# A change to a kernel

A Trainium2 kernel in raw Bass. Each change is traced through the code before it is run; then its result is given, and at the end why.

## The inputs

From the reference program:

~~~python
D_MODEL = 1024
BATCH = 1
SEQ = 256
DEPTH = 2
N_META = 16
N_HEADS = 16
N_KV_HEADS = 4
HEAD_DIM = 64
GROUP = N_HEADS // N_KV_HEADS
WINDOW = 128
BLOCK = 128
ATTN_SCALE = 1.0 / math.sqrt(HEAD_DIM)
Q_DIM = N_HEADS * HEAD_DIM
KV_DIM = N_KV_HEADS * HEAD_DIM
QKV_DIM = Q_DIM + 2 * KV_DIM
NEG_INF = -1e30
NUM_BUCKETS = 32
MAX_EXACT = NUM_BUCKETS // 2
MAX_DISTANCE = 128
RWKV_HEAD = 64
RWKV_HEADS = D_MODEL // RWKV_HEAD
D_DECAY_LORA = 64
D_AAA_LORA = 64
D_GATE_LORA = 160
GN_EPS = 64e-5
D_FF = int(round(8 * D_MODEL / 3 / 256)) * 256
N_EXPERTS = 8
TOP_K = 2
D_FF_EXPERT = 7 * D_MODEL // 2
ALPHA = (2 * DEPTH) ** 0.25
BETA = (8 * DEPTH) ** -0.25
LN_EPS = 1e-5
N_ATTN = (DEPTH + 1) // 2
N_RWKV = DEPTH // 2
kernel_name = "hybrid_swa_sink_rwkv7_moe_deepnorm"
~~~

The reference program's inputs, by name, type and shape:

~~~text
x: float32 [1, 256, 1024]
meta_tokens: float32 [16, 1024]
rel_bias: float32 [32, 16]
ln_mix_g: float32 [2, 1024]
ln_mix_b: float32 [2, 1024]
ln_ffn_g: float32 [2, 1024]
ln_ffn_b: float32 [2, 1024]
attn_w_qkv: float32 [1, 1024, 1536]
attn_b_qkv: float32 [1, 1536]
attn_sinks: float32 [1, 16]
attn_w_o: float32 [1, 1024, 1024]
rwkv_mu: float32 [1, 6, 1024]
rwkv_w0: float32 [1, 1024]
rwkv_w1: float32 [1, 1024, 64]
rwkv_w2: float32 [1, 64, 1024]
rwkv_a0: float32 [1, 1024]
rwkv_a1: float32 [1, 1024, 64]
rwkv_a2: float32 [1, 64, 1024]
rwkv_g1: float32 [1, 1024, 160]
rwkv_g2: float32 [1, 160, 1024]
rwkv_k_k: float32 [1, 1024]
rwkv_k_a: float32 [1, 1024]
rwkv_r_k: float32 [1, 16, 64]
rwkv_w_rkv: float32 [1, 3, 1024, 1024]
rwkv_lnx_g: float32 [1, 1024]
rwkv_lnx_b: float32 [1, 1024]
rwkv_w_o: float32 [1, 1024, 1024]
ffn_w_gu: float32 [1, 1024, 5632]
ffn_w_down: float32 [1, 2816, 1024]
moe_router: float32 [1, 1024, 8]
moe_w_gu: float32 [1, 8, 1024, 7168]
moe_w_down: float32 [1, 8, 3584, 1024]
~~~

## The kernel

This version passes the check below. Parts that the changes do not touch are left out, as marked.

~~~python
from contextlib import ExitStack
import numpy as np
import concourse.bass as bass
from concourse import mybir
from concourse.alu_op_type import AluOpType as ALU
F32, I32 = mybir.dt.float32, mybir.dt.int32
F32R = mybir.dt.float32r
ACT = mybir.ActivationFunctionType
AX = mybir.AxisListType
P = 128
D = 1024
KC = D // P
N_META, SEQ = 16, 256
T = N_META + SEQ
HEADS, KV_HEADS, HD = 16, 4, 64
# ... lines 16 to 19 left out
LN_EPS, GN_EPS = 1e-5, 64e-5
# ... lines 21 to 42 left out
CH = 64
N_CH = 1 + SEQ // CH
START = [0] + [N_META + CH * i for i in range(SEQ // CH)]
TEXT = slice(N_META, T)
LEVELS = [2, 4, 8, 16, 32]
# ... lines 48 to 95 left out
PRE = {n: i + 1 for i, n in enumerate(["omk", "restart", "starts", "scan0", "scan1", "a_em", "em_omk", "k_em",
# ... lines 97 to 106 left out
OUT_PIECE = D // QUADS
BIG = 2 * QUADS * PIECE
PH = KC // 2
BIG_GU = 2 * GROUPS * PH
BIG_EXPERT = BIG_GU + D_FFE * D // P // BIG
# ... lines 112 to 124 left out
def gn_scaled(k):
    return GN_ROOT + (1 if k == 0 else 2 * k)
def gn_out(k):
    return GN_ROOT + (2 * k + 3 if k < KC - 1 else 2 * KC)
# ... lines 129 to 135 stand in the diff
MASKS = ["low2", "low2T", "upper_eq", "upper"] + [f"off{b}" for b in LEVELS] + ["eye64"]
def build(nc, A, OUT):
    ctx = ExitStack()
    with ctx:
# ... lines 140 to 145 left out
        with nc.sbuf_tensor("z", [P, KC, T], F32) as z, nc.sbuf_tensor("sq", [P, KC, T], F32) as sq:
            pass
        z_r, sq_r = sb("z_rounded", [P, KC, T], F32R), sb("sq_rounded", [P, KC, T], F32R)
        rstd = sb("rstd", [P, T])
        eye = sb("eye", [P, P])
        ones_d = sb("ones_d", [P, P])
        same_head = sb("same_head", [P, P])
# ... lines 153 to 156 left out
        with nc.sbuf_tensor("arena", [P, ARENA], F32) as arena, nc.sbuf_tensor("spare", [P, SPARE], F32) as spare:
# ... lines 158 to 163 left out
        PS = ctx.enter_context(nc.psum_tensor("PS", [P, 8, 512], F32))
        scratch = nc.dram_tensor("bias_lines", (HEADS, 2 * LINE), F32, kind="Internal").ap()
        def carve(start, *shape, memory=arena):
            n = int(np.prod(shape))
            assert start + n <= memory.shape[1], (start, shape)
            v = memory[:, start:start + n]
            if len(shape) == 1:
                return v
# ... lines 172 to 183 stand in the diff
            return vec[:, VCOL[name]:VCOL[name] + KC].unsqueeze(2).broadcast_to([P, KC, n])
        qx = carve(0, KC, T)
        kx = carve(2176, 2, T + 1)
# ... lines 187 to 189 left out
        bias = carve(4196, HEADS * KN_ALL)
# ... lines 191 to 196 left out
        rbias = carve(20132, HEADS)
        bv = carve(20148, 256)
        sinks = carve(20404, HEADS)
# ... lines 200 to 203 left out
        def bias_of(t):
            n = Q_TILES[t][2] + 1
            s = HEADS * KN_AT[t]
            return bias[:, s:s + HEADS * n].rearrange("p (h k) -> p h k", h=HEADS)
# ... lines 208 to 215 left out
        r_ = carve(0, KC, T)
# ... lines 217 to 223 left out
        mix_w, mix_a, mix_g = carve(0, KC, T), carve(2176, KC, T), carve(4352, KC, T)
        lora1 = carve(12928, KC, 288)
        g2 = carve(17408, 2, D)
        w2a2 = carve(19584, D)
        hidden = carve(6528, 3, T)
        mix = [carve(OV, KC, T), carve(0, KC, T), carve(OV, KC, T)]
# ... lines 230 to 237 stand in the diff
        em = cum
        slot = [carve(OV + 512 * i, KC, CH) for i in range(7)]
        um, otm, xm, sam, st, *vnat = slot
        pair = [carve(OV + 512 * (7 + 2 * i), 2, KC, CH) for i in range(6)]
        b_ra, k_ra, bk_nat = pair[0:2], pair[2:4], pair[4:6]
        gated_y = carve(6528, KC, T)
# ... lines 244 to 247 left out
        t_both = [carve(OV + 512 * (19 + 2 * i), 2, KC, CH) for i in range(2)]
        tm, ttm = [t[:, 0] for t in t_both], [t[:, 1] for t in t_both]
        otm = [otm, carve(OV + 512 * 23, KC, CH)]
        x_all = sb("x_all", [P, KC, EXPERTS * CAP])
        hid_T = sb("hid_T", [P, GROUPS, BLOCKS, PIECE])
        hn_hi = sb("hn_hi", [P, TT, D], F32R)
        hn_lo = sb("hn_lo", [P, TT, D], F32R)
        ROWS_AT = KC * EXPERTS * CAP + GROUPS * BLOCKS * PIECE
        WORK_AT = ROWS_AT + 2 * TT * D
# ... lines 257 to 263 left out
        def next_of(*shape):
            taken[0] += int(np.prod(shape))
            return carve(taken[0] - int(np.prod(shape)), *shape, memory=experts)
        hid = next_of(BLOCKS, PIECE)
        y_rows = next_of(D)
# ... lines 269 to 273 left out
        before = next_of(EXPERTS, EXPERTS)
# ... lines 275 to 333 left out
        ln_pe = [sem(f"ln{i}_sums") for i in range(4)]
        ln_dve = [sem(f"ln{i}_vector_steps") for i in range(4)]
        ln_act = [sem(f"ln{i}_scalar_steps") for i in range(4)]
        mixed, xx_steps = sem("mixed"), sem("shift_steps")
        rkv_kept = sem("rkv_kept")
        l1_ps, l1_kept = sem("lora_in_psum"), sem("lora_kept")
# ... lines 340 to 346 left out
        gn_dve, gn_act, gn_pe = sem("gn_vector_steps"), sem("gn_scalar_steps"), sem("gn_sums")
# ... lines 348 to 361 left out
        def _(sp):
# ... lines 363 to 417 left out
            for k in range(0, KC, 2):
                sp.wait_ge(ln_act[3], LN_READY + k + 1)
# ... lines 420 to 422 left out
        def _(pool):
            pool.dma_start(bv[0:1, :], A["b_v"]).then_inc(s_bv, 16)
            pool.dma_start(sinks[:, :], A["sinks"].broadcast_to([P, HEADS])).then_inc(s_sinks, 16)
# ... lines 426 to 444 left out
            pool.dma_start(ones_d[:, :], A["squares"][:, P:2 * P]).then_inc(s_const, 16)
            pool.dma_start(same_head[:, :], A["squares"][:, 2 * P:3 * P]).then_inc(s_const, 16)
            pool.dma_start(mean_head[:, :], A["squares"][:, 3 * P:4 * P]).then_inc(s_const, 16)
            pool.dma_start(masks[:, :, :], A["masks"]).then_inc(s_const, 16)
            pool.dma_start(to_head[:, :, :], A["to_head"]).then_inc(s_const, 16)
            pool.dma_start(from_head[:, :, :], A["from_head"]).then_inc(s_const, 16)
# ... lines 451 to 464 left out
            def sum_front(l):
                cols = columns_of(l)
# ... lines 467 to 476 left out
            pool.dma_start(lora1[:, :, :], A["lora1"]).then_inc(s_lora1, 16)
# ... lines 478 to 484 left out
            for part, c, *level in order:
# ... lines 486 to 500 left out
                elif part == "level":
                    for g in range(2):
# ... lines 503 to 505 left out
                        pool.tensor_tensor(out=otm[len(levels_done) % 2][at], in0=ltm[q][at],
                                           in1=mask(f"off{LEVELS[level[0]]}"), op=ALU.mult).then_inc(c_pool, 1)
                    levels_done.append((c, level[0]))
                elif part == "x" and c:
                    at = (slice(None), slice(None), slice(START[c], START[c] + n))
                    pool.tensor_tensor(out=z[at], in0=r_[at], in1=k_[at], op=ALU.mult).then_inc(rk_steps, 1)
                    pool.wait_ge(rk_steps, c)
                    pool.tensor_tensor(out=z[at], in0=z[at], in1=v_all("r_k", n), op=ALU.mult).then_inc(rk_set, 1)
            for m in range(KC):
                pool.wait_ge(gn_dve, GN_NORMED + m)
# ... lines 516 to 524 left out
        def _(pe):
# ... lines 526 to 542 left out
            def linear(base, outs, chunks, x_hi, x_lo, ready, kept=None, before_out=0, cols=slice(0, T)):
                for n in range(base, base + outs * chunks // TILES):
# ... lines 545 to 547 left out
                    def before(i):
                        _, m, k = tiles[i]
                        if k == 0 and m == 2 and base == SL_DN:
                            pe.wait_ge(gu_free, FT + 2)
                        if k == 0 and kept is not None and m + before_out >= 8:
                            pe.wait_ge(kept, m + before_out - 7)
                        if m == 0:
# ... lines 555 to 565 stand in the diff
                    if l == 0:
                        mm.then_inc(gu_free, 2)
                    for k in range(FRONT, KC):
                        pe.wait_ge(zsum[l], k + 1)
                        mm = pe.matmul(PS[:, 0, cols], ones_d[:, :], z[:, k, cols], start=False, stop=k == KC - 1)
# ... lines 571 to 580 stand in the diff
                pe.matmul(PS[0:HEADS, i, 0:n], rbias[0:33, :], onehot[0:33, 512 * i:512 * i + n],
                          start=True, stop=True).then_inc(s_line_ps, 1)
            for i in range(3):
                pe.matmul(PS[:, 7, 0:256], onehot[0:33, 0:P], onehot[0:33, 0:256], start=True, stop=True)
# ... lines 585 to 715 left out
            pe.wait_ge(gu_free, FT + 1)
            linear(SL_DN, 8, FT, lambda k: dh_hi[:, k, :], lambda k: dh_lo[:, k, :], (dense_split, lambda k: k + 1))
            layer_norm(1)
# ... lines 719 to 733 stand in the diff
                if i >= 8:
                    x = ITEMS[i - 8][0] == "g"
                    pe.wait_ge(g_kept if x else l2_kept,
                               len([0 for y in ITEMS[:i - 7] if (y[0] == "g") == x]))
            pe.wait_ge(s_lora2, 32)
            pe.wait_ge(l1_kept, 2)
            for i, (name, m) in enumerate(ITEMS):
                at = slice(P * m, P * (m + 1))
                if name == "g" and m % 4 == 0:
                    for j in range(4):
                        bank_free(i + j)
                        pe.matmul(PS[:, (i + j) % 8, 0:T], g2[:, 0, P * (m + j):P * (m + j + 1)], hidden[:, 1, :],
                                  start=True, stop=False)
                    for j in range(4):
                        pe.matmul(PS[:, (i + j) % 8, 0:T], g2[32 * j:32 * j + 32, 1, P * (m + j):P * (m + j + 1)],
                                  hidden[32 * j:32 * j + 32, 2, :], start=False, stop=True).then_inc(l2_ps, 1)
                elif name == "w":
                    bank_free(i)
                    bank_free(i + 1)
                    for p in range(2):
                        pe.matmul(PS[:, (i + p) % 8, 0:T], w2a2[64 * p:64 * p + 64, at],
                                  hidden[64 * p:64 * p + 64, 0, :], start=True, stop=True).then_inc(l2_ps, 1)
            def head_rows_of_k():
# ... lines 757 to 772 stand in the diff
                for n in range(SL_RKV + 4 * i, SL_RKV + 4 * (i + 1)):
                    base = SL_RKV + 4 * i
                    def before(t):
# ... lines 776 to 789 left out
                    cols = TEXT if i == 2 else slice(0, T)
                    products(n, n % 2, P, [(t, mix_hi[i][:, k, cols], mix_lo[i][:, k, cols],
                                            PS[:, R_BANK[m] if i == 2 else m, cols], k == 0, k == KC - 1)
# ... lines 793 to 798 left out
            def group_norm():
                pe.wait_ge(c_dve, len(DV))
                for m in range(KC):
                    pe.wait_ge(c_act, AV["y", N_CH - 1, 0, m // 4])
# ... lines 803 to 814 stand in the diff
                    for i, (lhsT, rhs) in enumerate(pairs):
                        for p in range(2):
                            mm = pe.matmul(PS[64 * p:64 * p + n_out, b + g, at:at + width],
# ... lines 818 to 821 left out
            def rows_of(x, c):
                return lambda m, p: x[64 * p:64 * p + 64, m, START[c]:START[c] + CH]
            def by_token(x, c, width):
                return lambda m, p: x[64 * p:64 * p + tokens_of(c), m, 0:width]
            def with_r_kk(x, c, g, b):
                n = tokens_of(c)
                for m in range(4 * g, 4 * g + 4):
                    out = PS[:, b + g, 2 * CH * (m % 4):2 * CH * (m % 4 + 1)].rearrange("p (k t) -> p k t", k=2)
                    for p in range(2):
                        mm = pe.matmul(out[64 * p:64 * p + CH, :, 0:n], rows_of(x, c)(m, p),
# ... lines 832 to 834 left out
            def transposed(g, b, col, x, n):
                for m in range(4 * g, 4 * g + 4):
                    for p in range(2):
                        mm = pe.matmul(PS[64 * p:64 * p + CH, b + g, col + CH * (m % 4):col + CH * (m % 4 + 1)],
                                       x(m, p), masks[64 * p:64 * p + 64, MASKS.index("eye64"), :],
# ... lines 840 to 850 left out
            for part, c, *level in order:
# ... lines 852 to 888 left out
                elif part == "x":
# ... lines 890 to 892 left out
                    for g in range(2):
# ... lines 894 to 897 left out
                        per_head(g, 4, n, CH, *pairs)
                elif part == "sa":
                    for g in range(2):
                        dv(g, "xm", c)
                        dv(g, "t+", c, last)
                        per_head(g, 6, n, CH, (by_token(ttm[q], c, n), by_token(xm, c, CH)))
                elif part == "y":
                    pairs = [(by_token(sam, c, CH), by_token(mrb[q], c, n)),
                             (by_token(vnat[q], c, CH), by_token(mrk[q], c, n))]
                    if c:
                        pairs.append((state, by_feature(r_, c)))
# ... lines 909 to 913 left out
                elif part[:-1] == "bonus":
# ... lines 915 to 921 left out
                    for m in range(4):
                        mm = pe.matmul(PS[:, m, TEXT], same_head[:, :], z[:, 4 * i + m, TEXT], start=True, stop=True)
                    mm.then_inc(c_pe, 1)
                else:
                    for g in range(2):
# ... lines 927 to 933 stand in the diff
            def tokens_at(t):
                return slice(N_META + P * t, N_META + P * (t + 1))
            def tokens_to_rows(t, ks=range(KC)):
# ... lines 937 to 942 left out
            for k in range(KC):
                pe.wait_ge(ln_act[2], LN_READY + k)
                mm = pe.matmul(PS[0:EXPERTS, 6, TEXT], router[:, k, :], h[:, k, TEXT], start=k == 0, stop=k == KC - 1)
# ... lines 946 to 1001 left out
            def scatter(q, e, part):
                pe.wait_ge(yn_split, 2 * q + (part + 1))
                bank = 4 + 2 * part
# ... lines 1005 to 1014 left out
            def expert(o, q, e):
# ... lines 1016 to 1022 left out
                def gate_or_up(i, w):
                    phase, bank = i // PH, 3 * (i // PH % 2)
# ... lines 1025 to 1075 left out
            sums_of_last_norm(4 * EXPERTS - 3).then_inc(ln_pe[3], 1)
# ... lines 1077 to 1089 left out
        def _(act):
            def round_slab(n):
# ... lines 1092 to 1095 left out
                act.activation(w_hi[:, n % 2, :], ring[:, n % SLOTS, :], ACT.Copy).then_inc(hi_set, 1)
            def round_quarter(n, i):
# ... lines 1098 to 1101 left out
                act.activation(quarter(w_hi[:, n % 2, :], i), quarter(ring[:, n % SLOTS, :], i), ACT.Copy)\
                   .then_inc(hi_set if i == 3 else part_hi, 1)
            def layer_norm(l):
                cols = columns_of(l)
                for k in range(KC):
# ... lines 1107 to 1113 stand in the diff
                        act.activation(h_hi[:, k, :], z[:, k, :], ACT.Identity, bias=v_of(f"b{l}", k))\
                           .then_inc(h_hi_set, 1)
                for k in range(KC):
                    act.wait_ge(ln_dve[l], 11 + k)
                    act.activation(h[:, k, cols], z[:, k, cols], ACT.Identity, bias=v_of(f"b{l}", k))\
                       .then_inc(ln_act[l], 1)
            act.wait_ge(s_h0, 16)
            for k in range(KC):
                if k == 4:
                    act.wait_ge(s_h0_rest, 16)
                act.activation(sq_r[:, k, :], h[:, k, :], ACT.Copy).then_inc(h_hi_set, 1)
            for i in range(4):
                act.wait_ge(loaded[0] if i == 3 else first_part[i], 16)
                act.activation(quarter(w_hi[:, 0, :], i), quarter(ring[:, 0, :], i), ACT.Copy)\
# ... lines 1128 to 1132 left out
            for j in range(2):
                act.activation(kx[:, j, 1:T + 1], PS[:, j, 0:T], ACT.Identity, bias=v_of("b_k", j)).then_inc(qkv_kept, 1)
            act.wait_ge(qkv_kept, 2)
            act.wait_ge(s_ones, 2)
            act.activation(kx_last[:, :, 0:17], kx[:, :, 0:17], ACT.Copy).then_inc(qkv_kept, 1)
            act.activation(kx_last[:, :, 17:KN_MAX], kx[:, :, 65:T + 1], ACT.Copy).then_inc(qkv_kept, 1)
            round_slab(SL_Q + 1)
            act.wait_ge(slab_used, SL_V + 1)
            for t in range(3):
                n = min(P, T - P * t)
                act.activation(vn[0:n, t, :] if t < 2 else v_tail[0:n, :], PS[0:n, 2 + t, 0:256], ACT.Copy)\
# ... lines 1144 to 1156 left out
            def keep_out(w):
# ... lines 1158 to 1160 left out
                act.activation(o_hi[:, m:m + 2, q0:q0 + qn],
                               PS[:, 4 + w % 2, 0:2 * qn].rearrange("p (m q) -> p m q", m=2), ACT.Copy).then_inc(o_kept, 1)
# ... lines 1163 to 1191 left out
            def round_hidden(f):
                act.wait_ge(gu_free, f + 3)
                act.activation(dh_hi[:, f, :], dh[:, f % 2, :], ACT.Copy).then_inc(dense_hi, 1)
            for f in range(FT):
# ... lines 1196 to 1199 left out
                act.activation(sg[:, :], PS[:, 2 * (f % 2), 0:T], ACT.Sigmoid).then_inc(dense_sig, 1)
# ... lines 1201 to 1205 left out
            layer_norm(1)
            def round_mix(i, ks):
                for k in ks:
# ... lines 1209 to 1219 stand in the diff
                act.wait_ge(l2_ps, i + 1)
                out, bias = (cum, "w0") if name == "w" else (a_, "a0")
                act.activation(out[:, m, :], PS[:, i % 8, 0:T], ACT.Sigmoid, bias=v_of(bias, m)).then_inc(l2_kept, 1)
                if name == "a":
                    round_mix(0, [m])
            for j in range(12):
# ... lines 1226 to 1228 left out
                if j < 8:
                    act.wait_ge(slab_used, n + 1)
                    for m in (2 * j % 8, 2 * j % 8 + 1):
                        act.activation((v_, k_)[j // 4][:, m, :], PS[:, m, 0:T], ACT.Copy).then_inc(rkv_kept, 1)
# ... lines 1233 to 1242 left out
                if j in (6, 7):
                    act.wait_ge(mixed, 48)
                    act.wait_ge(rkv_kept, 8 + 4 * (j - 5))
                    for k in range(4 * (j - 6), 4 * (j - 5)):
                        a = act.activation(z[:, k, :], k_[:, k, :], ACT.Square, scale=v_of("k_k", k))
                    a.then_inc(pre_act, 1)
                if j == 7:
                    for k in range(KC):
                        a = act.activation(kk[:, k, :], k_[:, k, :], ACT.Copy, scale=v_of("k_k", k))
                    a.then_inc(pre_act, 1)
                if j == 8:
                    act.wait_ge(pre_dve, PRE["sums"])
                    act.activation(rstd[0:HEADS, :], rstd[0:HEADS, :], ACT.Sqrt).then_inc(pre_act, 1)
            order, PT, DV, AV, PV = recurrence_order()
            kept = 0
            for part, c, *level in order:
# ... lines 1259 to 1267 left out
                for g in range(2):
# ... lines 1269 to 1275 left out
                    elif part == "y":
                        out, rows = r_[:, heads, start:start + n], rows[:, :, 0:n]
                    else:
                        out = (xm if part == "x" else sam)[:, heads, :]
                    act.activation(out, rows, ACT.Copy).then_inc(c_act, 1)
# ... lines 1281 to 1284 left out
                        round_quarter(SL_O2, j)
            assert kept == len(AV)
            for m in range(KC):
# ... lines 1288 to 1294 stand in the diff
                act.activation(out_hi[:, k, TEXT], r_[:, k, TEXT], ACT.Copy).then_inc(out_hi_set, 1)
            for n in range(SL_O2 + 2, SL_MOE):
                round_slab(n)
            layer_norm(2)
            def round_rows(o):
                for t in range(TT):
                    act.wait_ge(hn_ps, TT * o + (t + 1))
                    act.activation(hn_hi[:, t, :].rearrange("p (b c) -> p b c", b=2), PS[:, 2 * t:2 * t + 2, :],
                                   ACT.Copy).then_inc(hn_hi_set, 1)
            def keep_gathered(o):
                for j in range(0, JOBS, 2):
                    half, k = divmod(j, KC)
                    act.wait_ge(x_ps, JOBS * o + (j + 1))
                    act.activation(x_all[:, k, HALF * half:HALF * (half + 1)], PS[:, X_BANK[j % 8], 0:HALF],
                                   ACT.Copy).then_inc(x_kept_a, 1)
            def expert(o, q, e):
                if e:
                    round_out(q - 1, e - 1)
                else:
                    act.wait_ge(put_ps, o + 1)
                    for c in range(2):
                        act.activation(put[0:CAP, 4 * c:4 * c + 4, :].rearrange("p (b e) t -> p b (e t)", b=2),
                                       PS[0:CAP, 4 + 2 * c:6 + 2 * c, :], ACT.Copy).then_inc(put_kept, 1)
                for g in range(GROUPS):
# ... lines 1319 to 1321 left out
                    act.activation(hid, PS[:, 0:BLOCKS, 0:PIECE], ACT.Sigmoid).then_inc(gated, 1)
            def round_out(q, e):
                act.wait_ge(big_used, BIG_EXPERT * q + BIG_EXPERT)
                for j in (0, 2):
                    for b in range(BLOCKS):
                        a = act.activation(*moved(j, b), ACT.Copy)
                    a.then_inc(y_moved_a, 1)
                gate = slot_gate[0:CAP, e:e + 1]
                for i in range(2):
# ... lines 1331 to 1333 left out
                    act.activation(yn_hi[0:CAP, at], y_rows[0:CAP, at], ACT.Copy, scale=gate).then_inc(yn_rounded, 1)
            round_rows(0)
            act.activation(z[:, :, TEXT], h[:, :, TEXT], ACT.Copy, scale=ALPHA).then_inc(zsum[3], 1)
# ... lines 1337 to 1354 left out
        def _(dve):
            class Steps:
                def __init__(self, s, n=0):
                    self.s, self.n = s, n
                def step(self, ins):
                    self.n = self.n + 1
                    ins.then_inc(self.s, 1)
                    dve.wait_ge(self.s, self.n)
                def mark(self, ins):
                    self.n = self.n + 1
                    ins.then_inc(self.s, 1)
            tt = lambda o, a, b, op=ALU.mult: dve.tensor_tensor(out=o, in0=a, in1=b, op=op)
# ... lines 1367 to 1375 left out
            def residual(l, base, chunks, cols=slice(0, T), first_bank=0):
                slabs = KC * chunks // TILES
                for n in range(slabs):
                    dve.wait_ge(slab_used, base + n + 1)
                    for m in range(KC):
                        if (chunks * (m + 1) - 1) // TILES == n:
                            dve.scalar_tensor_tensor(out=z[:, m, cols], in0=h[:, m, cols], scalar=ALPHA,
                                                     in1=PS[:, (m + first_bank) % 8, cols],
                                                     op0=ALU.mult, op1=ALU.add).then_inc(zsum[l], 1)
                    if base + n + 2 < SL_MOE and n < slabs - 1:
                        split_slab(base + n + 2)
            def layer_norm(l):
                s = Steps(ln_dve[l])
                dve.wait_ge(ln_pe[l], 1)
                dve.wait_ge(zsum[l], 8 if l < 3 else 4 * EXPERTS + 1)
                cols = columns_of(l)
# ... lines 1392 to 1403 stand in the diff
                    split_normed(KC - 1)
                    split_slab(SL_GU + 1)
            def split_normed(k):
                dve.wait_ge(h_hi_set, KC + k + 1)
                dve.wait_ge(ln_dve[0], 11 + k)
                dve.scalar_tensor_tensor(out=h_lo[:, k, :], in0=z[:, k, :], scalar=v_of("b0", k),
                                         in1=h_hi[:, k, :].bitcast(F32), op0=ALU.add, op1=ALU.subtract).then_inc(h_split, 1)
            for i in range(3):
                n = min(512, 2 * LINE - 512 * i)
                dve.wait_ge(s_line_ps, i + 1)
                dve.tensor_copy(line[0:HEADS, 512 * i:512 * i + n], PS[0:HEADS, i, 0:n]).then_inc(s_line, 1)
# ... lines 1415 to 1419 left out
            def biased(u):
# ... lines 1421 to 1427 left out
                sc.step(dve.scalar_tensor_tensor(
                    out=pr[0:qn, u % 4, :, 0:kn + 1],
                    in0=PS[0:qn, 0:2, 0:kn + 1], scalar=-HD ** -0.5, in1=bias_of(t)[0:qn, 2 * m:2 * m + 2, :], op0=ALU.mult, op1=ALU.subtract))
                sc.mark(dve.tensor_reduce(out=mn[0:qn, u % 4, :], in_=pr[0:qn, u % 4, :, 0:kn + 1], axis=AX.X, op=ALU.min))
# ... lines 1432 to 1476 left out
            dve.wait_ge(ln_act[0], LN_READY + 7)
# ... lines 1478 to 1480 left out
            def shift(k):
                dve.wait_ge(ln_act[1], LN_READY + k)
                tt(z[:, k, 1:T], h[:, k, 0:T - 1], h[:, k, 1:T], ALU.subtract)
                s.mark(dve.tensor_scalar(z[:, k, 0:1], h[:, k, 0:1], -1.0, None, ALU.mult))
            def mixture(out, name, k):
                dve.scalar_tensor_tensor(out=out[:, k, :], in0=z[:, k, :], scalar=v_of(name, k),
                                         in1=h[:, k, :], op0=ALU.mult, op1=ALU.add).then_inc(mixed, 1)
# ... lines 1488 to 1519 left out
            def keep_r(m):
                dve.wait_ge(pre_act, PRE_A["e1"])
                dve.memset(r_[:, m, 0:N_META], 0.0)
                tt(r_[:, m, TEXT], PS[:, R_BANK[m], TEXT], e1[:, m, TEXT]).then_inc(r_kept, 1)
            pre("omk", dve.tensor_scalar(omk, vec[:, VCOL["k_a"]:VCOL["k_a"] + KC], -1.0, 1.0, ALU.mult, ALU.add))
# ... lines 1525 to 1596 left out
            gn = Steps(gn_dve)
# ... lines 1598 to 1602 left out
            def step(ins):
                ins.then_inc(c_dve, 1)
                steps.append(ins)
# ... lines 1606 to 1611 left out
            for part, c, *level in order:
# ... lines 1613 to 1626 left out
                if part == "first":
                    at = MASKS.index("upper_eq")
                    wide = [P, 2, KC // 2, n]
                    for x, out, b in (("b_ra", b_ra[q], 0), ("k_ra", k_ra[q], 2)):
                        for g in range(2):
                            dve.wait_ge(c_pe, PT[x, c, 0, g])
                            begin()
                            step(tt(out[:, :, 4 * g:4 * g + 4, 0:n],
# ... lines 1635 to 1637 left out
                    both(None, tm[q], tm[q], mask("eye64", n), ALU.add)
                    for g in range(2):
                        begin()
                        step(dve.tensor_copy(vnat[q][:, 4 * g:4 * g + 4, :],
                                             PS[:, g, 256:512].rearrange("p (m t) -> p m t", m=4)))
                elif part == "level":
                    kinds = slice(0, 2) if i < len(levels_of(c)) - 1 else slice(1, 2)
                    for g in range(2):
# ... lines 1646 to 1648 left out
                        step(tt(t, t, PS[:, 2 + g, :].rearrange("p (k m t) -> p k m t", k=2, m=4)[:, kinds, :, 0:n],
                                ALU.add))
# ... lines 1651 to 1653 left out
                elif part[:-1] == "bonus":
# ... lines 1655 to 1657 left out
                    step(tt(z[:, 4 * i:4 * i + 4, TEXT], PS[:, 0:4, TEXT], v_[:, 4 * i:4 * i + 4, TEXT]))
                    gated_bonus(i)
                elif part == "s":
                    both("s", st, st, 6, ALU.add, width=CH)
                    both(None, st, st, wc[:, :, c:c + 1].broadcast_to([P, KC, CH]), width=CH)
            assert len(steps) == len(DV)
            for m in range(KC):
# ... lines 1665 to 1679 stand in the diff
                left(out_lo[:, k, TEXT], r_[:, k, TEXT], out_hi[:, k, TEXT], out_hi_set, k + 1, out_split)
            scale(0)
            for k in range(KC):
                if k + 1 < KC:
                    scale(k + 1)
                dve.wait_ge(gn_dve, gn_scaled(k))
                gn.mark(tt(r_[:, k, TEXT], r_[:, k, TEXT], z[:, k, TEXT], ALU.add))
                assert gn.n == gn_out(k)
# ... lines 1688 to 1691 left out
            residual(2, SL_O2, KC, TEXT)
# ... lines 1693 to 1696 left out
            s.mark(dve.tensor_copy(logits_T, PS[0:EXPERTS, 6, TEXT]))
            assert s.n == RT_LOGITS
            dve.wait_ge(rt_pe, 2)
            s.step(dve.tensor_copy(lg[:, :, :], PS[:, 6, 0:TT * EXPERTS].rearrange("p (t e) -> p t e", t=TT)))
            four = [P, TT, EXPERTS, EXPERTS]
            other, own = lg[:, :, :].unsqueeze(2).broadcast_to(four), lg[:, :, :].unsqueeze(3).broadcast_to(four)
            s.step(tt(cmp_b[:, :, :, :], other, own, ALU.is_equal))
            s.step(tt(cmp_b[:, :, :, :], cmp_b[:, :, :, :], before[:, :, :].unsqueeze(1).broadcast_to(four)))
            s.step(tt(cmp_a[:, :, :, :], other, own, ALU.is_gt))
            s.step(tt(cmp_a[:, :, :, :], cmp_a[:, :, :, :], cmp_b[:, :, :, :], ALU.add))
            s.step(dve.tensor_reduce(out=sel[:, :, :], in_=cmp_a[:, :, :, :], axis=AX.X, op=ALU.add))
            s.step(dve.tensor_scalar(sel[:, :, :], sel[:, :, :], 2.0, None, ALU.is_lt))
            assert s.n == RT_SEL
            two = [P, TT, EXPERTS]
            s.step(dve.tensor_reduce(out=top[:, :], in_=lg[:, :, :], axis=AX.X, op=ALU.max))
# ... lines 1712 to 1768 left out
            def add_out(q, part):
                dve.wait_ge(scattered, 2 * q + (part + 1))
                for i in range(2):
                    m = 4 * part + 2 * i
                    at = z[:, m:m + 2, N_META:T]
                    tt(at, at, PS[:, 4 + 2 * part + i, :].rearrange("p (m t) -> p m t", m=2), ALU.add).then_inc(zsum[3], 1)
# ... lines 1775 to 1824 left out
def t5_buckets():
    n = np.arange(T)
    f = np.maximum(n, 1).astype(np.float32)
    large = 16 + (np.log(f / np.float32(16)) / np.float32(np.log(8.0)) * np.float32(16)).astype(np.int32)
    return np.where(n < 16, n, np.minimum(large, 31))
def constants():
    onehot = np.zeros((33, 2, LINE), np.float32)
# ... lines 1832 to 1837 left out
    i = np.arange(P)
    eye = np.eye(P, dtype=np.float32)
    same = (i[:, None] // 64 == i[None, :] // 64).astype(np.float32)
    squares = np.concatenate([eye, np.full((P, P), 1.0 / D, np.float32), same, same / 64], 1).astype(np.float32)
    r, c = np.arange(CH)[:, None], np.arange(CH)[None, :]
# ... lines 1843 to 1846 left out
    masks = np.stack([np.concatenate([m[n], m[n]], 0) for n in MASKS], 1).astype(np.float32)
    before = np.broadcast_to((np.arange(8)[None, :] < np.arange(8)[:, None]).astype(np.float32), (P, 8, 8))
    places = np.zeros((P, PASSES * CAP + 2 * P), np.float32)
# ... lines 1850 to 1860 stand in the diff
    return [4 * (2 * (m // 4) + p) + m % 4 for m in range(8) for p in range(2)]
def layout(x, meta_tokens, rel_bias, ln_mix_g, ln_mix_b, ln_ffn_g, ln_ffn_b, attn_w_qkv, attn_b_qkv, attn_sinks,
           attn_w_o, rwkv_mu, rwkv_w0, rwkv_w1, rwkv_w2, rwkv_a0, rwkv_a1, rwkv_a2, rwkv_g1, rwkv_g2, rwkv_k_k,
# ... lines 1864 to 1866 left out
    feats = np.concatenate([np.arange(64 * q, 64 * q + 64) for q in order])
    wqkv, bqkv = attn_w_qkv[0], attn_b_qkv[0]
    wq, wk, wv = wqkv[:, :D][:, feats], wqkv[:, D:D + 256], wqkv[:, D + 256:]
# ... lines 1870 to 1874 left out
    for e in range(EXPERTS):
        gate_up = moe_w_gu[0, e].reshape(KC, P, 2, GROUPS, QUADS * PIECE).transpose(3, 2, 0, 1, 4)
        gate_up = gate_up.reshape(BIG_GU, 2, P, QUADS * PIECE).transpose(0, 2, 1, 3).reshape(BIG_GU, P, BIG)
        down = moe_w_down[0, e].reshape(GROUPS, QUADS, KT, 32, D).transpose(1, 3, 0, 2, 4).reshape(P, -1, BIG)
        moe += [gate_up, down.transpose(1, 0, 2)]
    vecs = [ln_mix_g[0], ln_mix_b[0], ln_ffn_g[0], ln_ffn_b[0], ln_mix_g[1], ln_mix_b[1], ln_ffn_g[1], ln_ffn_b[1],
            *rwkv_mu[0][[0, 2, 3, 1, 4, 5]], rwkv_w0[0], rwkv_a0[0], rwkv_k_k[0], rwkv_k_a[0],
            rwkv_r_k[0].reshape(-1), rwkv_lnx_g[0], rwkv_lnx_b[0], bqkv[:D][feats], bqkv[D:D + 256]]
    lora1 = np.concatenate([rwkv_w1[0], rwkv_a1[0], rwkv_g1[0]], 1).reshape(KC, P, 288).transpose(1, 0, 2)
    lora2 = np.zeros((P, 3, D), np.float32)
    lora2[0:64, 0], lora2[64:, 0] = rwkv_w2[0], rwkv_a2[0]
    lora2[:, 1], lora2[:, 2] = rwkv_g2[0][0:P], np.tile(rwkv_g2[0][P:], (4, 1))
    h0 = np.concatenate([meta_tokens, x[0]], 0)
    return {
        "h0": h0.T.reshape(KC, P, T).transpose(1, 0, 2),
        "slabs": np.concatenate(parts, 0),
        "moe": np.concatenate(moe, 0),
        "vecs": np.concatenate([chunked(v) for v in vecs], 1),
# ... lines 1893 to 1910 left out
~~~

## The check

Each version is built for the chip and then run in the instruction-level simulator with its race detector on. The run must end, and the outputs must be finite and agree with the reference within bounds. A version can fail by a data race, a semaphore race, a deadlock, NaN or inf, wrong values, a read of memory that it has not written, or a refusal by the build. The simulator fills memory that was never written with NaN and refuses most reads of bytes that still belong to an earlier tile.

## Change 1, to the kernel above

~~~diff
--- before.py
+++ after.py
@@ -129,7 +129,8 @@
 LN_READY = 10
 FRONT = 6
 ARENA = 28800
-SPARE = 2432
+SPARE = 2496
+NORM_BANK = [4, 4, 0, 4]
 BIG_SLOTS_AT, BIG_PUT, BIG_SCATTER = 0, 1, 1
 BLK = 32
 BLOCKS = CAP // BLK
@@ -172,12 +173,14 @@
             names = "abcde"[:len(shape)]
             return v.rearrange(f"p ({' '.join(names)}) -> p {' '.join(names)}", **dict(zip(names, shape)))
         masks = carve(0, len(MASKS), CH, memory=spare)
-        to_head = carve(len(MASKS) * CH, KC, HEADS, memory=spare)
-        from_head = carve(len(MASKS) * CH + KC * HEADS, KC, P, memory=spare)[0:HEADS]
+        to_head = carve(len(MASKS) * CH, KC, 32, memory=spare)
+        from_head = carve(len(MASKS) * CH + KC * 32, KC, P, memory=spare)
         def quarter(x, i):
             return x[:, GROUP * i:GROUP * (i + 1)]
         def columns_of(l):
             return slice(N_META if l > 1 else 0, T)
+        def by_group(x):
+            return x.rearrange("p (j c) -> p j c", j=4)
         def v_of(name, m):
             return vec[:, VCOL[name] + m:VCOL[name] + m + 1]
         def v_all(name, n=T):
@@ -230,8 +233,8 @@
         mix_hi = [sq_r, rounded("mix_k_hi", 6528, [P, KC, T]), sq_r]
         mix_lo = [rounded("mix_lo", OV, [P, KC, T]), rounded("mix_k_lo", 0, [P, KC, T])]
         mix_lo.append(mix_lo[0])
-        omk = carve(1856, KC, memory=spare)
-        restart = carve(1856 + KC, 2, T, memory=spare)
+        omk = carve(1920, KC, memory=spare)
+        restart = carve(1920 + KC, 2, T, memory=spare)
         out_hi = rounded("out_hi", 2176, [P, KC, T])
         out_lo = rounded("out_lo", 4352, [P, KC, T])
         e1 = carve(OV + T * KC, KC, T)
@@ -555,11 +558,12 @@
                             pe.wait_ge(ready[0], ready[1](k))
                     products(n, n % 2, P, [(t, x_hi(k), x_lo(k), PS[:, m, cols], k == 0, k == chunks - 1)
                                            for t, m, k in tiles], before=before)
-            def keep_clock(n):
+            def keep_clock(n, bank):
                 for _ in range(n):
-                    pe.matmul(PS[:, 7, 0:P], same_head[:, :], ones_d[:, :], start=True, stop=True)
+                    pe.matmul(PS[:, bank, 0:P], same_head[:, :], ones_d[:, :], start=True, stop=True)
             def layer_norm(l):
                 cols = columns_of(l)
+                n = (cols.stop - cols.start) // 4
                 if l < 3:
                     pe.wait_ge(z_front[l], FRONT - 1)
                     mm = pe.matmul(PS[:, 0, cols], ones_d[:, :], sq[:, KC - 1, cols], start=True, stop=False)
@@ -571,10 +575,19 @@
                     mm.then_inc(ln_pe[l], 1)
                 for k in range(KC):
                     pe.wait_ge(ln_act[l], k + 1)
-                    mm = pe.matmul(PS[:, 1, cols], ones_d[:, :], sq[:, k, cols], start=k == 0, stop=k == KC - 1)
+                    for j in range(4):
+                        mm = pe.matmul(PS[32 * j:32 * j + 32, 1, 0:n], ones_d[:, 0:32], by_group(sq[:, k, cols])[:, j, :],
+                                       start=k == 0, stop=k == KC - 1)
                 mm.then_inc(ln_pe[l], 1)
                 if l < 3:
-                    keep_clock((16, 28, 13)[l])
+                    keep_clock(10, 7)
+                pe.wait_ge(ln_dve[l], KC + 2)
+                for j in range(4):
+                    mm = pe.matmul(PS[:, NORM_BANK[l] + j, 0:n], ones_d[32 * j:32 * j + 1, :], rstd[32 * j:32 * j + 1, 0:n],
+                                   start=True, stop=True)
+                mm.then_inc(ln_pe[l], 1)
+                if l == 1:
+                    keep_clock(12, 3)
             pe.wait_ge(s_attn, 32)
             for i in range(3):
                 n = min(512, 2 * LINE - 512 * i)
@@ -719,15 +732,15 @@
             pe.wait_ge(s_lora1, 16)
             for k in range(KC):
                 pe.wait_ge(mixed, k + 1)
-                pe.matmul(PS[:, 2, 0:T], lora1[:, k, 128:256], mix_g[:, k, :], start=k == 0, stop=k == KC - 1)
+                pe.matmul(PS[:, 0, 0:T], lora1[:, k, 128:256], mix_g[:, k, :], start=k == 0, stop=k == KC - 1)
                 for q in range(4):
-                    mm = pe.matmul(PS[32 * q:32 * q + 32, 3, 0:T], lora1[:, k, 256:288], mix_g[:, k, :],
+                    mm = pe.matmul(PS[32 * q:32 * q + 32, 1, 0:T], lora1[:, k, 256:288], mix_g[:, k, :],
                                    start=k == 0, stop=k == KC - 1)
             mm.then_inc(l1_ps, 1)
             for k in range(KC):
                 pe.wait_ge(mixed, 8 + 2 * (k + 1))
                 for p, x in ((0, mix_w), (1, mix_a)):
-                    mm = pe.matmul(PS[64 * p:64 * p + 64, 4, 0:T], lora1[:, k, 64 * p:64 * p + 64], x[:, k, :],
+                    mm = pe.matmul(PS[64 * p:64 * p + 64, 2, 0:T], lora1[:, k, 64 * p:64 * p + 64], x[:, k, :],
                                    start=k == 0, stop=k == KC - 1)
             mm.then_inc(l1_ps, 1)
             def bank_free(i):
@@ -757,16 +770,16 @@
                 pe.wait_ge(pre_act, PRE_A["square"])
                 pe.wait_ge(rkv_kept, 16)
                 for m in range(KC):
-                    mm = pe.matmul(PS[0:HEADS, 7, 0:T], to_head[:, m, :], z[:, m, :], start=m == 0, stop=m == KC - 1)
+                    mm = pe.matmul(PS[0:HEADS, 7, 0:T], to_head[:, m, 0:HEADS], z[:, m, :], start=m == 0, stop=m == KC - 1)
                 mm.then_inc(pre_pe, 1)
             def norms_of_k():
                 pe.wait_ge(pre_dve, PRE["root"])
                 pe.wait_ge(r_kept, 2)
                 for m in range(6):
-                    pe.matmul(PS[:, (4 + m) % 8, 0:T], from_head[:, m, :], rstd[0:HEADS, :], start=True, stop=True)
+                    pe.matmul(PS[:, (4 + m) % 8, 0:T], from_head[0:HEADS, m, :], rstd[0:HEADS, :], start=True, stop=True)
                 for m in range(6, KC):
                     for i in range(2):
-                        mm = pe.matmul(PS[:, 4 + 2 * (m - 6) + i, T:T + T // 2], from_head[:, m, :],
+                        mm = pe.matmul(PS[:, 4 + 2 * (m - 6) + i, T:T + T // 2], from_head[0:HEADS, m, :],
                                        rstd[0:HEADS, T // 2 * i:T // 2 * (i + 1)], start=True, stop=True)
                 mm.then_inc(pre_pe, 1)
             for i in range(3):
@@ -803,12 +816,16 @@
                     pe.matmul(PS[:, m, TEXT], mean_head[:, :], r_[:, m, TEXT], start=True, stop=True).then_inc(gn_pe, 1)
                 for m in range(KC):
                     pe.wait_ge(gn_act, m + 1)
-                    mm = pe.matmul(PS[0:HEADS, 0, TEXT], to_head[:, m, :], sq[:, m, TEXT], start=m == 0, stop=m == KC - 1)
+                    for j in range(4):
+                        mm = pe.matmul(PS[32 * j:32 * j + 32, 0, 0:CH], to_head[:, m, :],
+                                       by_group(sq[:, m, TEXT])[:, j, :], start=m == 0, stop=m == KC - 1)
                 mm.then_inc(gn_pe, 1)
                 pe.wait_ge(gn_dve, GN_ROOT)
                 for m in range(KC):
-                    pe.matmul(PS[:, m, TEXT], from_head[:, m, :], rstd[0:HEADS, TEXT], start=True, stop=True)\
-                        .then_inc(gn_pe, 1)
+                    for j in range(4):
+                        mm = pe.matmul(PS[:, 4 + j, CH * m:CH * (m + 1)], from_head[32 * j:32 * j + HEADS, m, :],
+                                       rstd[32 * j:32 * j + HEADS, 0:CH], start=True, stop=True)
+                    mm.then_inc(gn_pe, 1)
             def per_head(g, b, n_out, width, *pairs, col=0):
                 for m in range(4 * g, 4 * g + 4):
                     at = col + CH * (m - 4 * g)
@@ -927,7 +944,6 @@
                         per_head(g, 6, 64, CH, (by_token(bnat[q], c, CH), by_token(sam, c, CH)),
                                  (by_token(knat[q], c, CH), by_token(vnat[q], c, CH)))
             group_norm()
-            pe.wait_ge(gn_dve, gn_scaled(1))
             linear(SL_O2, 8, KC, lambda k: out_hi[:, k, TEXT], lambda k: out_lo[:, k, TEXT], (out_split, lambda k: k + 1),
                    cols=TEXT)
             layer_norm(2)
@@ -1107,7 +1123,8 @@
                     act.wait_ge(ln_dve[l], k + 1)
                     act.activation(sq[:, k, cols], z[:, k, cols], ACT.Square).then_inc(ln_act[l], 1)
                 act.wait_ge(ln_dve[l], 9)
-                act.activation(rstd[:, cols], rstd[:, cols], ACT.Sqrt).then_inc(ln_act[l], 1)
+                n = (cols.stop - cols.start) // 4
+                act.activation(rstd[:, 0:n], rstd[:, 0:n], ACT.Sqrt).then_inc(ln_act[l], 1)
                 if l == 0:
                     for k in range(KC):
                         act.wait_ge(ln_dve[l], 11 + k)
@@ -1209,11 +1226,11 @@
                     act.wait_ge(mixed, 24 + 8 * i + k + 1)
                     act.activation(mix_hi[i][:, k, :], mix[i][:, k, :], ACT.Copy).then_inc(mix_hi_set, 1)
             act.wait_ge(l1_ps, 1)
-            act.activation(hidden[:, 1, :], PS[:, 2, 0:T], ACT.Sigmoid)
-            act.activation(hidden[:, 2, :], PS[:, 3, 0:T], ACT.Sigmoid).then_inc(l1_kept, 1)
+            act.activation(hidden[:, 1, :], PS[:, 0, 0:T], ACT.Sigmoid)
+            act.activation(hidden[:, 2, :], PS[:, 1, 0:T], ACT.Sigmoid).then_inc(l1_kept, 1)
             act.wait_ge(l1_ps, 2)
-            act.activation(hidden[0:64, 0, :], PS[0:64, 4, 0:T], ACT.Tanh)
-            act.activation(hidden[64:128, 0, :], PS[64:128, 4, 0:T], ACT.Copy).then_inc(l1_kept, 1)
+            act.activation(hidden[0:64, 0, :], PS[0:64, 2, 0:T], ACT.Tanh)
+            act.activation(hidden[64:128, 0, :], PS[64:128, 2, 0:T], ACT.Copy).then_inc(l1_kept, 1)
             for i, (name, m) in enumerate(ITEMS):
                 if name == "g":
                     continue
@@ -1288,7 +1305,7 @@
                 act.wait_ge(gn_dve, GN_NORMED + m)
                 act.activation(sq[:, m, TEXT], r_[:, m, TEXT], ACT.Square).then_inc(gn_act, 1)
             act.wait_ge(gn_dve, GN_SUM)
-            act.activation(rstd[0:HEADS, TEXT], rstd[0:HEADS, TEXT], ACT.Sqrt).then_inc(gn_act, 1)
+            act.activation(rstd[:, 0:CH], rstd[:, 0:CH], ACT.Sqrt).then_inc(gn_act, 1)
             round_slab(SL_O2 + 1)
             for k in range(KC):
                 act.wait_ge(gn_dve, gn_out(k))
@@ -1392,12 +1409,15 @@
                 for k in range(KC):
                     s.mark(dve.tensor_tensor(out=z[:, k, cols], in0=z[:, k, cols], in1=PS[:, 0, cols], op=ALU.subtract))
                 dve.wait_ge(ln_pe[l], 2)
-                s.mark(dve.tensor_scalar(rstd[:, cols], PS[:, 1, cols], LN_EPS, None, ALU.add))
+                n, bank = (cols.stop - cols.start) // 4, NORM_BANK[l]
+                s.mark(dve.tensor_scalar(rstd[:, 0:n], PS[:, 1, 0:n], LN_EPS, 1.0 / D ** 2, ALU.add, ALU.mult))
                 dve.wait_ge(ln_act[l], 9)
-                s.step(dve.reciprocal(rstd[:, cols], rstd[:, cols]))
+                s.step(dve.reciprocal(rstd[:, 0:n], rstd[:, 0:n]))
+                dve.wait_ge(ln_pe[l], 3)
                 for k in range(KC):
-                    s.mark(dve.scalar_tensor_tensor(out=z[:, k, cols], in0=z[:, k, cols], scalar=v_of(f"g{l}", k),
-                                                    in1=rstd[:, cols], op0=ALU.mult, op1=ALU.mult))
+                    s.mark(dve.scalar_tensor_tensor(out=by_group(z[:, k, cols]), in0=by_group(z[:, k, cols]),
+                                                    scalar=v_of(f"g{l}", k), in1=PS[:, bank:bank + 4, 0:n],
+                                                    op0=ALU.mult, op1=ALU.mult))
                     if l == 0 and k:
                         split_normed(k - 1)
                 if l == 0:
@@ -1665,15 +1685,16 @@
                 dve.wait_ge(gn_pe, m + 1)
                 gn.mark(tt(r_[:, m, TEXT], r_[:, m, TEXT], PS[:, m, TEXT], ALU.subtract))
             dve.wait_ge(gn_pe, KC + 1)
-            gn.mark(dve.tensor_scalar(rstd[0:HEADS, TEXT], PS[0:HEADS, 0, TEXT], 1.0 / HD, GN_EPS, ALU.mult, ALU.add))
+            gn.mark(dve.tensor_scalar(rstd[:, 0:CH], PS[:, 0, 0:CH], 1.0 / HD, GN_EPS, ALU.mult, ALU.add))
             assert gn.n == GN_SUM
             dve.wait_ge(gn_act, KC + 1)
-            gn.mark(dve.reciprocal(rstd[0:HEADS, TEXT], rstd[0:HEADS, TEXT]))
+            gn.mark(dve.reciprocal(rstd[:, 0:CH], rstd[:, 0:CH]))
             def scale(k):
                 dve.wait_ge(gn_pool, k + 1)
                 dve.wait_ge(gn_pe, KC + 2 + k)
-                gn.mark(dve.scalar_tensor_tensor(out=r_[:, k, TEXT], in0=gated_y[:, k, TEXT], scalar=v_of("lnx_g", k),
-                                                 in1=PS[:, k, TEXT], op0=ALU.mult, op1=ALU.mult))
+                gn.mark(dve.scalar_tensor_tensor(out=by_group(r_[:, k, TEXT]), in0=by_group(gated_y[:, k, TEXT]),
+                                                 scalar=v_of("lnx_g", k), in1=PS[:, 4:8, CH * k:CH * (k + 1)],
+                                                 op0=ALU.mult, op1=ALU.mult))
                 assert gn.n == gn_scaled(k)
             def split_output(k):
                 dve.wait_ge(gn_dve, gn_out(k))
@@ -1850,11 +1871,12 @@
     places[:, :PASSES * CAP] = np.arange(PASSES * CAP) + 1.0
     places[:, -2 * P:-P] = i[:, None] < i[None, :]
     places[:, -P:] = 1.0
-    to_head = np.zeros((P, KC, HEADS), np.float32)
-    from_head = np.zeros((HEADS, KC, P), np.float32)
+    to_head = np.zeros((P, KC, 32), np.float32)
+    from_head = np.zeros((P, KC, P), np.float32)
     for m in range(KC):
         to_head[i, m, 2 * m + i // 64] = 1.0
-        from_head[2 * m + i // 64, m, i] = 1.0
+        for j in range(4):
+            from_head[32 * j + 2 * m + i // 64, m, i] = 1.0
     return {"to_head": to_head, "from_head": from_head, "places": places, "onehot": onehot.reshape(33, 2 * LINE), "squares": squares, "masks": masks,
             "before": np.ascontiguousarray(before)}
 def head_order():
~~~

### Trace

1. The hunks in order.
 - Constants: SPARE 2432→2496, new NORM_BANK [4,4,0,4].
 - `spare` carving: `to_head` is 32 wide, `from_head` covers all 128 partitions, and there is a new `by_group`.
 - `omk` and `restart` move to 1920.
 - `keep_clock` takes a bank.
 - PE layer_norm: variance goes to four column tiles of bank 1, columns 0:n. Four one-row matmuls broadcast `rstd` into banks NORM_BANK[l]+j, with a third `ln_pe` increment. `keep_clock(12, 3)` is added for l=1.
 - Lora banks 2,3,4 become 0,1,2 (PE and ACT).
 - `norms_of_k` and `head_rows_of_k` get slices.
 - PE group_norm: sums go to four column tiles of bank 0, scales to banks 4..7 at columns 64m.
 - `pe.wait_ge(gn_dve, gn_scaled(1))` before SL_O2 is removed.
 - ACT: Sqrt on the compact `rstd`, in both norms.
 - DVE: compact `rstd` with 1/D², products read from four PSUM banks, group norm likewise.
 - Host: replicated tables.

2. Do the `spare` regions overlap? MASKS has 4+5+1 = 10 names, so masks take 10·64 = 640. `to_head` takes 8·32 = 256, ending at 896. `from_head` takes 8·128 = 1024, ending at 1920. `omk` ends at 1928 and `restart` takes 2·272 = 544, ending at 2472 ≤ 2496. They are disjoint. Growth is 64 floats, 256 bytes per partition.

3. Who writes the new rows of `from_head`? The host array is now (P, KC, P), and the table is filled at rows 32j+2m+i//64. The `to_head` DMA lines printed move whole views; the `from_head` DMA is `from_head[:, :, :]`, now 128 partitions on both sides. `norms_of_k` uses rows 0:16, the j=0 copy, so its values are unchanged.

4. Layer norm arithmetic. For l=0, n = 272/4 = 68; for l=2, n = 64. The variance of column group j lands in partitions 32j..32j+31 of bank 1. `start` at k=0 in each of four quadrants clears only that quadrant's bits, as the Trainium skill's PSUM page states for a zero region, so the groups do not disturb each other. DVE forms (var+eps)/D²; root and reciprocal give D/sqrt(var+eps). The one-row weight `ones_d[32j:32j+1]` is 1/D, so the broadcast is the plain reciprocal root. Values agree.

5. Layer norm counts. `ln_dve`: eight subtractions, tensor_scalar 9, reciprocal 10. PE waits for KC+2 = 10, correct. `ln_pe`: 1 for the mean, 2 for the variance, 3 after j=3; DVE waits for 3 before any product. All four banks are therefore written before the DVE reads them. The products then mark 11..18, matching `11 + k` on ACT.

6. Does PE write banks 4..7 while DVE reads them in layer norm? For l=1 the following PE work is `keep_clock(12, 3)` on bank 3, then lora into banks 0, 1, 2. DVE's last reads of bank 0 (subtraction) and bank 1 (tensor_scalar) precede count 10. For l=2 the norm sits in banks 0..3 and the router uses bank 6. The first `keep_clock(10, 7)` comes before the broadcast on the same PE. These close. The line that starts `tokens_to_rows` is left out.

7. Lora move: ACT reads 0, 1, 2 exactly where PE now writes. ITEMS later write banks from 0 on, but only after `pe.wait_ge(l1_kept, 2)`, so both hidden reads are done. Closed.

8. Group norm sums. Bank 0 is written from m=0 after `gn_act` ≥ 1; ACT's square follows `GN_NORMED + m`, hence DVE's read of bank 0 in the m=0 subtraction is over. The `to_head` columns past 16 are zero, so rows 16..31 of each quadrant hold zero and then GN_EPS, finite. DVE reads all 128 partitions, all written. Closed.

9. Group norm scales, by hand. PE waits for GN_ROOT, then for m=0 writes bank 4 cols 0:64, bank 5 cols 0:64, bank 6, bank 7, and `mm.then_inc(gn_pe, 1)` raises `gn_pe` to KC+2 = 10. It goes straight on to m=1: banks 4..7 again, cols 64:128, and so to m=7, cols 448:512. No wait stands in this m loop. Operand rows are 32j..32j+15 and each row tile has its own bank, so PE against PE is fine.

10. Does DVE read those banks meanwhile? `scale(0)` waits for `gn_pe` ≥ KC+2+0 = 10 and `gn_pool` ≥ 1, then reads `PS[:, 4:8, 0:64]`, all partitions of banks 4..7. At that moment PE may have m=1..7 left, 28 matmuls into the same banks and quadrants. The columns differ, so no value is overwritten. The Trainium skill's PSUM page, though, says a TensorE write and a VectorE read in one bank and quadrant collide even at disjoint columns, and that guarding goes by bank, not address. In the old code scale m owned bank m, so the per-m increment was safe.

11. Could something hold DVE until PE has finished? `dve.wait_ge(gn_pool, k + 1)` is the other gate; Pool's lines there are partly left out, and the printed loop waits on `gn_dve` ≥ GN_NORMED+m, counts reached before the root. Pool's work for k=0 can thus be done long before. `scale(1)` needs only `gn_pe` ≥ 11, and so on. The reciprocal at GN_ROOT precedes PE's loop, so DVE is already waiting when the first increment arrives. No printed line orders m=1's write against `scale(0)`'s read. The overlap is the normal course, not a rare one.

12. Removed wait before SL_O2: linear's first write goes to bank 0 after `out_split` ≥ 1. Banks 0..3 were last read before GN_ROOT. Banks 4..7 come only after tile m=0 has waited for `out_split` up to 8, which follows `scale(7)` on DVE. This removal closes.

13. Operand rules: each DVE product has one PSUM input and a [P,1] scalar; the PSUM read spans several banks, which the Trainium skill's advanced page allows. No refusal appears.

14. Weighing: arithmetic, counts and space agree throughout. The one open place is step 10, PE filling banks 4..7 for later heads while DVE reads them for earlier ones, met on the ordinary schedule. The forecast is a PSUM bank conflict in the group norm; the remaining doubt is whether the detector counts disjoint columns of one bank.

Verdict before the run: it fails with a data race (chance of passing: 24 in 100).

### Result

The version failed with a data race.

~~~text
PsumBankConflict: PSUM bank conflict (core 0): DVE READ(PS) and the earlier PE WRITE(PS) both use PSUM bank 4, partitions 0-31, and nothing orders them: the earlier instruction is PE instruction #5134 and engine DVE is only synchronized with PE instructions through #5125.
Prior Instruction I-5485 :  PE Matmult out=[dt.float32@PS_set+2240:[[4096, 128], [1, 64]]] in=[dt.float32@rstd_set:[[272, 16], [1, 64]], dt.float32@spare_set+1280:[[2496, 16], [1, 128]]] start_tensor_calc=True stop_tensor_calc=True tile_size=(32, 128) tile_position=(0, 0) 
Current Instruction I-21523 : DVE TensorScalarPtr wait:S[gn_sums]>=10 out=[dt.float32@arena_set+16:[[28800, 128], [1, 256]]] in=[dt.float32@arena_set+6544:[[28800, 128], [1, 256]], dt.float32@vec_set+152:[[178, 128], [1, 1]], dt.float32@PS_set+2048:[[4096, 128], [512, 4], [1, 64]]] op0=AluOpType.mult reverse0=False op1=AluOpType.mult reverse1=False apply_transpose=False is_tensor_scalar_addr=False is_scalar_tensor_tensor=True is_tensor_tensor_scan=False negate_second_output=False  update:S[gn_vector_steps]++1
~~~

## Trying a fix

Step 10 found it: `wait:S[gn_sums]>=10` covers PE through #5125, the m=0 write. PE #5134 is m=3, j=0: +2240 is bank 4, column 192, unordered against `scale(0)`. Every scale needs `gn_pe` at `2 * KC + 1`, its count after m=7.

~~~diff
--- before.py
+++ after.py
@@ -1692,5 +1692,5 @@
             def scale(k):
                 dve.wait_ge(gn_pool, k + 1)
-                dve.wait_ge(gn_pe, KC + 2 + k)
+                dve.wait_ge(gn_pe, 2 * KC + 1)
                 gn.mark(dve.scalar_tensor_tensor(out=by_group(r_[:, k, TEXT]), in0=by_group(gated_y[:, k, TEXT]),
                                                  scalar=v_of("lnx_g", k), in1=PS[:, 4:8, CH * k:CH * (k + 1)],
~~~

The means raise `gn_pe` to 8, the sums to 9 and the eight scale groups to 17, so every read of banks 4 to 7 follows every write of that loop. PE waits for nothing from the scales inside it, so no deadlock arises. Space is unchanged. The main risk is a fault hidden so far: the l=2 norm's reads of banks 0 to 3 against the partly left-out `tokens_to_rows` code. A pass is the likelier outcome. Chance of passing: 82 in 100.

The patched version passed the check.

The run confirms that waiting for 17 orders the reads of every `scale(k)` behind PE's writes in the scale loop; the patched version was not run on a chip. The words "every read of banks 4 to 7" hold for the scales only: the subtractions of the means read those banks before that loop. The patch cures the fault: each `scale(k)` reads all four shared banks, so no lower count is enough. It gives up the overlap of the DVE products with PE's later broadcasts and keeps the whole layout change. The pass also shows no conflict at `tokens_to_rows`, the risk that the forecast named. No printed place needs the same mend.

## Why change 1 failed

The deciding rule is in the message and in the PSUM page that step 10 names: two engines conflict by bank and quadrant, disjoint columns included. By that page a chip can be harmed too, where the two accesses meet in time: error 1004 and mostly wrong data for the reader (not run).

Before the change, head chunk m's scale went into bank m, so a count per m guarded a whole bank.

The trace in hindsight. The forecast was right. Steps 9 to 11 decided it, and they hold. The message settles the doubt left in step 14: the detector does count disjoint columns of one bank.

Some steps lean on left-out lines: step 6, which says nothing of PE's work after the norms l = 0 and l = 3; step 8, for the value of `GN_NORMED`; step 11, for Pool's loop and "DVE is already waiting"; and step 12, for the tile order in `linear`. The patched version keeps step 12's removed wait out and passes.

To carry over. When a change moves per-item PSUM results from one bank each to columns of shared banks, recount each reader's wait: it must cover every PE write into those banks and quadrants that does not itself wait for the read, not only the columns read.
